# Final RMSNorm and output path reworked: transposes pipelined into the last FFN down phase, with per-token scaling at the end and output buffers moved over the activation splits

A Trainium2 kernel in raw Bass, reviewed for correctness before it was run.

## The reference

~~~python
import math
import jax, jax.numpy as jnp
from jax import lax
import numpy as np
D_MODEL = 1024
BATCH = 1
SEQ = 512
DEPTH = 2
DEC_BATCH = 8
DEC_SEQ = 1
PAST_LEN = 4096
PAGE_SIZE = 128
N_MIXERS = 2
N_RET_LAYERS = (DEPTH + N_MIXERS - 1) // N_MIXERS
N_GDN_LAYERS = DEPTH // N_MIXERS
RET_HEADS = 4
RET_DK = D_MODEL // RET_HEADS
RET_DV = 2 * RET_DK
RET_IN = 2 * RET_HEADS * RET_DK + 2 * RET_HEADS * RET_DV
RET_CHUNK = 64
ROPE_BASE = 10000.0
GDN_HEADS = 8
GDN_DK = 128
GDN_DV = 128
GDN_QKV = GDN_HEADS * (2 * GDN_DK + GDN_DV)
GDN_IN = GDN_QKV + GDN_HEADS * GDN_DV + 2 * GDN_HEADS
CONV_W = 4
GDN_CHUNK = 64
D_FF = 2816
EPS = 1e-6
kernel_name = 'retention_gdn_macaron_decode_step'
def _rmsnorm(x, g):
    xf = x.astype(jnp.float32)
    y = xf * lax.rsqrt(jnp.mean(xf * xf, axis=-1, keepdims=True) + EPS)
    return (y * g.astype(jnp.float32)).astype(x.dtype)
def _swiglu(x, w_gu, w_down):
    a, b = jnp.split(x @ w_gu, 2, axis=-1)
    return (jax.nn.silu(a) * b) @ w_down
def _l2norm(x):
    return x * lax.rsqrt(jnp.sum(x * x, axis=-1, keepdims=True) + EPS)
def _rotate(x, pos):
    theta = 1.0 / (ROPE_BASE ** jnp.linspace(0.0, 1.0, x.shape[-1] // 2, dtype=jnp.float32))
    ang = pos[:, None] * theta[None, :]
    cos = jnp.cos(ang)[None, :, None, :]
    sin = jnp.sin(ang)[None, :, None, :]
    x1 = x[..., 0::2]
    x2 = x[..., 1::2]
    return jnp.stack([x1 * cos - x2 * sin, x2 * cos + x1 * sin], axis=-1).reshape(x.shape)
def _to_chunks(x, c):
    B, T = x.shape[:2]
    n = -(-T // c)
    x = jnp.pad(x, [(0, 0), (0, n * c - T)] + [(0, 0)] * (x.ndim - 2))
    x = x.reshape((B, n, c) + x.shape[2:])
    return jnp.swapaxes(x, 2, 3)
def _from_chunks(o, T):
    B, n, H, c, e = o.shape
    return jnp.swapaxes(o, 2, 3).reshape(B, n * c, H, e)[:, :T]
def _retention(h, pos0, S0, w_in, w_out):
    f32 = jnp.float32
    B, T, _ = h.shape
    qd = RET_HEADS * RET_DK
    vd = RET_HEADS * RET_DV
    q, k, v, gate = jnp.split(h @ w_in, [qd, 2 * qd, 2 * qd + vd], axis=-1)
    pos = jnp.arange(T, dtype=f32) + pos0
    q = _rotate(q.reshape(B, T, RET_HEADS, RET_DK).astype(f32), pos)
    k = _rotate(k.reshape(B, T, RET_HEADS, RET_DK).astype(f32), pos) * (RET_DK ** -0.5)
    v = v.reshape(B, T, RET_HEADS, RET_DV).astype(f32)
    log_gamma = jnp.log(1.0 - 2.0 ** (-5.0 - jnp.arange(RET_HEADS, dtype=f32)))
    a = jnp.broadcast_to(log_gamma, (B, T, RET_HEADS))
    c = min(RET_CHUNK, T)
    qc, kc, vc, ac = _to_chunks(q, c), _to_chunks(k, c), _to_chunks(v, c), _to_chunks(a, c)
    b = jnp.cumsum(ac, axis=-1)
    causal = jnp.tril(jnp.ones((c, c), dtype=bool))
    decay = jnp.exp(jnp.where(causal, b[..., :, None] - b[..., None, :], -jnp.inf))
    P = jnp.einsum('bnhid,bnhjd->bnhij', qc, kc) * decay
    intra = jnp.einsum('bnhij,bnhje->bnhie', P, vc)
    b_last = b[..., -1:]
    q_dec = qc * jnp.exp(b)[..., None]
    k_dec = kc * jnp.exp(b_last - b)[..., None]
    c_dec = jnp.exp(b_last[..., 0])
    def step(S, xs):
        qd_, kd_, v_, cd_ = xs
        inter = jnp.einsum('bhcd,bhde->bhce', qd_, S)
        S = cd_[..., None, None] * S + jnp.einsum('bhcd,bhce->bhde', kd_, v_)
        return S, inter
    xs = (jnp.moveaxis(q_dec, 1, 0), jnp.moveaxis(k_dec, 1, 0), jnp.moveaxis(vc, 1, 0), jnp.moveaxis(c_dec, 1, 0))
    S, inter = lax.scan(step, S0.astype(f32), xs)
    o = _from_chunks(intra + jnp.moveaxis(inter, 0, 1), T)
    o = o * lax.rsqrt(jnp.mean(o * o, axis=-1, keepdims=True) + EPS)
    o = o.reshape(B, T, vd) * jax.nn.silu(gate.astype(f32))
    return o.astype(h.dtype) @ w_out, S
def _gated_delta(h, conv_buf, S0, w_in, conv_w, a_log, dt_bias, norm_w, w_out):
    f32 = jnp.float32
    B, T, _ = h.shape
    H, DK, DV = GDN_HEADS, GDN_DK, GDN_DV
    qkv, z, beta_raw, a_raw = jnp.split(h @ w_in, [GDN_QKV, GDN_QKV + H * DV, GDN_QKV + H * DV + H], axis=-1)
    xp = jnp.concatenate([conv_buf.astype(qkv.dtype), qkv], axis=1)
    new_buf = xp[:, T:]
    conv = xp[:, 0:T].astype(f32) * conv_w[0].astype(f32)
    for j in range(1, CONV_W):
        conv = conv + xp[:, j:j + T].astype(f32) * conv_w[j].astype(f32)
    qkv = jax.nn.silu(conv)
    q, k, v = jnp.split(qkv, [H * DK, 2 * H * DK], axis=-1)
    q = _l2norm(q.reshape(B, T, H, DK)) * (DK ** -0.5)
    k = _l2norm(k.reshape(B, T, H, DK))
    v = v.reshape(B, T, H, DV)
    beta = jax.nn.sigmoid(beta_raw.astype(f32))
    a = -jnp.exp(a_log.astype(f32)) * jax.nn.softplus(a_raw.astype(f32) + dt_bias.astype(f32))
    c = min(GDN_CHUNK, T)
    qc, kc, vc = _to_chunks(q, c), _to_chunks(k, c), _to_chunks(v, c)
    bc, ac = _to_chunks(beta, c), _to_chunks(a, c)
    b = jnp.cumsum(ac, axis=-1)
    diff = b[..., :, None] - b[..., None, :]
    strict = jnp.tril(jnp.ones((c, c), dtype=bool), -1)
    causal = jnp.tril(jnp.ones((c, c), dtype=bool))
    L = jnp.einsum('bnhid,bnhjd->bnhij', kc, kc) * jnp.exp(jnp.where(strict, diff, -jnp.inf)) * bc[..., :, None]
    rhs = jnp.concatenate([vc * bc[..., None], kc * (bc * jnp.exp(b))[..., None]], axis=-1)
    sol = lax.linalg.triangular_solve(L + jnp.eye(c, dtype=f32), rhs, left_side=True, lower=True, unit_diagonal=True)
    U, Wk = sol[..., :DV], sol[..., DV:]
    P = jnp.einsum('bnhid,bnhjd->bnhij', qc, kc) * jnp.exp(jnp.where(causal, diff, -jnp.inf))
    b_last = b[..., -1:]
    q_dec = qc * jnp.exp(b)[..., None]
    k_dec = kc * jnp.exp(b_last - b)[..., None]
    c_dec = jnp.exp(b_last[..., 0])
    def step(S, xs):
        qd_, kd_, u_, wk_, p_, cd_ = xs
        W = u_ - jnp.einsum('bhcd,bhde->bhce', wk_, S)
        o = jnp.einsum('bhcd,bhde->bhce', qd_, S) + jnp.einsum('bhij,bhje->bhie', p_, W)
        S = cd_[..., None, None] * S + jnp.einsum('bhcd,bhce->bhde', kd_, W)
        return S, o
    xs = tuple(jnp.moveaxis(t, 1, 0) for t in (q_dec, k_dec, U, Wk, P, c_dec))
    S, o = lax.scan(step, S0.astype(f32), xs)
    o = _from_chunks(jnp.moveaxis(o, 0, 1), T)
    o = o * lax.rsqrt(jnp.mean(o * o, axis=-1, keepdims=True) + EPS) * norm_w.astype(f32)
    o = o * jax.nn.silu(z.astype(f32).reshape(B, T, H, DV))
    return o.reshape(B, T, H * DV).astype(h.dtype) @ w_out, S, new_buf
def _trunk(x, pos0, s_ret, s_gdn, s_conv, norm_g, ffn_gu, ffn_down, ret_w_in, ret_w_out,
           gdn_w_in, gdn_conv_w, gdn_a_log, gdn_dt_bias, gdn_norm_w, gdn_w_out, final_g):
    new_ret, new_gdn, new_conv = [], [], []
    for i in range(DEPTH):
        x = x + 0.5 * _swiglu(_rmsnorm(x, norm_g[i, 0]), ffn_gu[i, 0], ffn_down[i, 0])
        hn = _rmsnorm(x, norm_g[i, 1])
        j = i // N_MIXERS
        if i % N_MIXERS == 0:
            m, s = _retention(hn, pos0, s_ret[j], ret_w_in[j], ret_w_out[j])
            new_ret.append(s.astype(s_ret.dtype))
        else:
            m, s, buf = _gated_delta(hn, s_conv[j], s_gdn[j], gdn_w_in[j], gdn_conv_w[j], gdn_a_log[j],
                                     gdn_dt_bias[j], gdn_norm_w[j], gdn_w_out[j])
            new_gdn.append(s.astype(s_gdn.dtype))
            new_conv.append(buf.astype(s_conv.dtype))
        x = x + m
        x = x + 0.5 * _swiglu(_rmsnorm(x, norm_g[i, 2]), ffn_gu[i, 1], ffn_down[i, 1])
    return _rmsnorm(x, final_g), jnp.stack(new_ret), jnp.stack(new_gdn), jnp.stack(new_conv)
def setup_inputs(seed: int = 0) -> dict:
    key = jax.random.key(seed)
    ks = jax.random.split(key, 17)
    f32 = jnp.float32
    def nrm(k, shape, scale):
        return jax.random.normal(k, shape, f32) * scale
    x_prompt = nrm(ks[0], (BATCH, SEQ, D_MODEL), 1.0)
    x_sample = nrm(ks[1], (DEC_BATCH, DEC_SEQ, D_MODEL), 1.0)
    state_ret = nrm(ks[2], (N_RET_LAYERS, DEC_BATCH, RET_HEADS, RET_DK, RET_DV), 1.0)
    state_gdn = nrm(ks[3], (N_GDN_LAYERS, DEC_BATCH, GDN_HEADS, GDN_DK, GDN_DV), 0.5)
    state_gdn_conv = nrm(ks[4], (N_GDN_LAYERS, DEC_BATCH, CONV_W - 1, GDN_QKV), 1.0)
    norm_g = 1.0 + nrm(ks[5], (DEPTH, 3, D_MODEL), 0.05)
    ffn_gu = nrm(ks[6], (DEPTH, 2, D_MODEL, 2 * D_FF), D_MODEL ** -0.5)
    ffn_down = nrm(ks[7], (DEPTH, 2, D_FF, D_MODEL), D_FF ** -0.5)
    ret_w_in = nrm(ks[8], (N_RET_LAYERS, D_MODEL, RET_IN), D_MODEL ** -0.5)
    ret_w_out = nrm(ks[9], (N_RET_LAYERS, RET_HEADS * RET_DV, D_MODEL), (RET_HEADS * RET_DV) ** -0.5)
    gdn_w_in = nrm(ks[10], (N_GDN_LAYERS, D_MODEL, GDN_IN), D_MODEL ** -0.5)
    gdn_conv_w = nrm(ks[11], (N_GDN_LAYERS, CONV_W, GDN_QKV), CONV_W ** -0.5)
    gdn_a_log = jnp.log(jax.random.uniform(ks[12], (N_GDN_LAYERS, GDN_HEADS), f32, 1.0, 16.0))
    dt = jnp.exp(jax.random.uniform(ks[13], (N_GDN_LAYERS, GDN_HEADS), f32, math.log(1e-3), math.log(1e-1)))
    gdn_dt_bias = dt + jnp.log(-jnp.expm1(-dt))
    gdn_norm_w = 1.0 + nrm(ks[14], (N_GDN_LAYERS, GDN_DV), 0.05)
    gdn_w_out = nrm(ks[15], (N_GDN_LAYERS, GDN_HEADS * GDN_DV, D_MODEL), (GDN_HEADS * GDN_DV) ** -0.5)
    final_g = 1.0 + nrm(ks[16], (D_MODEL,), 0.05)
    return {'x_prompt': x_prompt, 'x_sample': x_sample, 'state_ret': state_ret, 'state_gdn': state_gdn,
            'state_gdn_conv': state_gdn_conv, 'norm_g': norm_g, 'ffn_gu': ffn_gu, 'ffn_down': ffn_down,
            'ret_w_in': ret_w_in, 'ret_w_out': ret_w_out, 'gdn_w_in': gdn_w_in, 'gdn_conv_w': gdn_conv_w,
            'gdn_a_log': gdn_a_log, 'gdn_dt_bias': gdn_dt_bias, 'gdn_norm_w': gdn_norm_w,
            'gdn_w_out': gdn_w_out, 'final_g': final_g}
def reference(x_prompt, x_sample, state_ret, state_gdn, state_gdn_conv, norm_g, ffn_gu, ffn_down,
              ret_w_in, ret_w_out, gdn_w_in, gdn_conv_w, gdn_a_log, gdn_dt_bias, gdn_norm_w,
              gdn_w_out, final_g):
    bp = x_prompt.shape[0]
    zero_ret = jnp.zeros((N_RET_LAYERS, bp, RET_HEADS, RET_DK, RET_DV), state_ret.dtype)
    zero_gdn = jnp.zeros((N_GDN_LAYERS, bp, GDN_HEADS, GDN_DK, GDN_DV), state_gdn.dtype)
    zero_conv = jnp.zeros((N_GDN_LAYERS, bp, CONV_W - 1, GDN_QKV), state_gdn_conv.dtype)
    y_prompt, ret_p, gdn_p, conv_p = _trunk(
        x_prompt, 0.0, zero_ret, zero_gdn, zero_conv, norm_g, ffn_gu, ffn_down, ret_w_in, ret_w_out,
        gdn_w_in, gdn_conv_w, gdn_a_log, gdn_dt_bias, gdn_norm_w, gdn_w_out, final_g)
    y_sample, ret_s, gdn_s, conv_s = _trunk(
        x_sample, float(PAST_LEN), state_ret, state_gdn, state_gdn_conv, norm_g, ffn_gu, ffn_down,
        ret_w_in, ret_w_out, gdn_w_in, gdn_conv_w, gdn_a_log, gdn_dt_bias, gdn_norm_w, gdn_w_out, final_g)
    return (y_prompt, y_sample, ret_p, gdn_p, conv_p, ret_s, gdn_s, conv_s)
_drawn_inputs = setup_inputs
def setup_inputs(seed=0):
    import zlib
    import numpy as np
    out = dict(_drawn_inputs(seed))
    spreads = {}
    factors = {'gdn_norm_w': 2.707}
    for name, (base, spread) in spreads.items():
        noise = np.random.default_rng([zlib.crc32(name.encode()), seed]).standard_normal(out[name].shape)
        drawn = base * np.exp(spread * noise) if base else spread * noise
        out[name] = __import__('jax').numpy.asarray(drawn.astype(out[name].dtype))
    for name, factor in factors.items():
        out[name] = (out[name] * factor).astype(out[name].dtype)
    return out
~~~

## The kernel before

This version passed the check below.

Parts that the change does not touch are left out, as marked.

~~~python
from contextlib import ExitStack
import concourse.bass as bass
from concourse import mybir
F32 = mybir.dt.float32
F32R = mybir.dt.float32r
ALU = mybir.AluOpType
ACT = mybir.ActivationFunctionType
P = 128
D, SEQ, DEC = 1024, 512, 8
KT = D // P
NTOK = SEQ + DEC
HALF = NTOK // 2
FF = 2816
FT = FF // P
EPS = 1e-6
SLOT = 16 * P
RH, RK, RV = 4, 256, 512
RET_SCALE = RK ** -0.5
RING = 4
LOW = 32
Y_PARTS = ((0, 4), (4, 6), (6, 8))
class Steps:
    def __init__(self, names):
        self.names, self.seen = names.split(), 0
    def __call__(self, name, turn):
        return turn * len(self.names) + self.names.index(name) + 1
    def did(self, name):
        assert self.names[self.seen % len(self.names)] == name, (name, self.names[self.seen % len(self.names)])
        self.seen += 1
        return 1
RET_T = Steps("p0 p1 p23 k01 v0 v1 v2 k23 v3 vs o0 o1 b0 b1 o2 b2 b3 o3 s0 s1 n "
              "b4 b5 q0 q1 q2 q3 b6 b7 q4 q5 q6 q7 ns")
RET_V = Steps("q k pt0 pt1 pt23 k01 k23 vlo u0 w0 u1 w1 c0 c1 d0 d1 u2 w2 u3 w3 c2 c3 d2 d3 ro "
              "on0 u4 w4 u5 w5 c4 c5 d4 d5 y0 lo0 on1 u6 w6 u7 w7 c6 c7 d6 d7 y1 lo1 on2 y2 lo2 on3 "
              "os ossq rs osn ys2 yh2 yl2 y3 ys yh lo3 yl")
RET_A = Steps("g0 g1 g2 g3 v0 v1 v2 v3 vs o0 sq0 o1 sq1 o2 sq2 o3 sq3 s0 s1 root "
              "g4 g5 silu0 hi0 g6 g7 silu1 hi1 silu2 hi2 rs silu3 hi3")
RET_P = Steps("sum0 sum1 sum2 sum3")
RET_UNITS, RET_SLOTS = 20, 8
RET_SLOT_DONE = [0, 2, 4, 6, 8, 10, 12, 16, 20]
GH, GG, GC, LV = 8, 4, 4, 6
GDN_SLOTS, GDN_UNITS = 10, 24
GDN_SLOT_DONE = [0, 2, 4, 6, 8, 10, 12, 14, 16, 20, 24]
TAPS = 4
U_LEN = TAPS - 1 + SEQ + TAPS * DEC
C_LEN = U_LEN - (TAPS - 1)
TAIL = U_LEN - SEQ
FFN_WORDS = (2 + 2 * FT) * NTOK
GDN_WORDS = 24560
def pairs(before, level, late, samples=None, early={}, norm={}):
    out = []
    for p in range(2):
# ... lines 53 to 78 left out
PRE_T = Steps("cw ba tb bcol blast smp")
PRE_V = Steps("wg cw pk bf ba y m d di z w p0 p1 p2 p3 p4 p5 p6 l r sp a bcol cdl kd beb sma smb eab")
PRE_A = Steps("e na beta ebc cd kd ea")
TURN_AFTER = {n: n - 1 for n in range(1, 13)}
LENGTH_AFTER = {**{n: [n - 2] for n in range(2, 8)}, 8: [6, 7]}
SPREAD_AFTER = {(10, 1): [0], (11, 0): [1], (11, 1): [2], (12, 0): [3], (12, 1): [4, 5], (13, 0): [6], (13, 1): [7]}
SPREAD_BANK = (4, 4, 4, 4, 4, 6, 4, 6)
SPREAD_BEFORE = {1: 0, 2: 1, 3: 2, 4: 3, 6: 4, 7: 5}
GDN_T = Steps(" ".join([
# ... lines 88 to 95 left out
GDN_V = Steps(" ".join([
# ... lines 97 to 105 left out
GDN_A = Steps(" ".join([
# ... lines 107 to 111 left out
GDN_P = Steps(" ".join([
    pairs((["0 n1 l1", "1 n1 l1"], ["0 n1 l1", "1 n1 l1"]), ["l"], ["s2"], {2: ("", (0, 1), "se"), 4: ("", (2, 3), "se")})]))
class Phase:
    def __init__(self, kind, slots, units, cols, norm, index):
        self.per_slot, self.per_unit = max(slots, units) // slots, max(slots, units) // units
        self.kind, self.slots, self.units, self.cols, self.norm, self.index = kind, slots, units, cols, norm, index
# ... lines 118 to 121 left out
def plan():
# ... lines 123 to 140 left out
    return phases
def rolled(eng, n, body, peel_first=False):
    start = 0
    if peel_first:
        body(0, n == 1)
        start = 1
    if n - 1 > start:
        with eng.Fori(start, n - 1) as i:
            body(i, False)
    if n - 1 >= start:
        body(n - 1, True)
def build(nc, a, outs):
    with ExitStack() as ctx:
        def sb(name, shape, dt=F32, stack=ctx):
            return stack.enter_context(nc.sbuf_tensor(name, shape, dt))
        def sem(name):
            return ctx.enter_context(nc.semaphore(name))
        x = sb("x", [P, KT, NTOK])
        xh = sb("xh", [P, KT, NTOK], F32R)
        xl = sb("xl", [P, KT, NTOK], F32R)
        raw = sb("raw", [P, 2, SLOT])
        wh = sb("wh", [P, 2, SLOT], F32R)
        wl = sb("wl", [P, 2, SLOT], F32R)
        ident = sb("ident", [P, P])
        ones = sb("ones", [P, P])
        gains = sb("gains", [P, 56])
        gain_rows = sb("gain_rows", [56, P])
        eps = sb("eps", [P, 1])
        ssq = sb("ssq", [P, NTOK])
        sq = sb("sq", [P, 2, NTOK])
        rinv = sb("rinv", [P, NTOK])
        ps = ctx.enter_context(nc.psum_tensor("ps", [P, 8, 512], F32))
# ... lines 173 to 206 left out
        pre_landed = sem("pre_landed")
        pre_t, pre_v, pre_a = sem("pre_t"), sem("pre_v"), sem("pre_a")
        gdn_t, gdn_v, gdn_a, gdn_p = sem("gdn_t"), sem("gdn_v"), sem("gdn_a"), sem("gdn_p")
        c_landed = sem("c_landed")
        c_stored = sem("c_stored")
        g_landed = [sem(f"g_landed{n}") for n in range(RING)]
        g_stored = [sem(f"g_stored{n}") for n in range(RING)]
        gs_stored = sem("gs_stored")
        eps_set = sem("eps_set")
        rst_zero = sem("rst_zero")
        softplus_ready = sem("softplus_ready")
        y_ready, y_turned, y_out = sem("y_ready"), sem("y_turned"), sem("y_out")
        y_stored = sem("y_stored")
        phases = plan()
        def heads(ap):
            return ap.rearrange("p (h o) -> p h o", o=1).broadcast_to([P, ap.shape[1], P])
        def every(ap):
            return ap.rearrange("p (o n) -> p o n", o=1).broadcast_to([P, GG, P])
        def blocks(ap, l, odd):
            return ap.rearrange("p (m two j) -> p m two j", two=2, j=2 ** l)[:, :, odd, :]
        def flat(t):
            return t[:].rearrange("p h n -> p (h n)")
        def gather(n):
            return one_col[:, GH - 1 - n:2 * GH - 1 - n]
        def spread(n):
            return gpick[:, n:n + 1].broadcast_to([LOW + GH, P])
        def by_two(bank):
            return ps[:, bank, :].rearrange("p (h n) -> p h n", h=2)
        def by_head(bank, n=P):
            return ps[:, bank, 0:GG * n].rearrange("p (h n) -> p h n", h=GG)
        with ExitStack() as st:
# ... lines 238 to 318 left out
        gsq, roots_o, rst_o = gk, gv[0:GH, 0, :], gyl[0:LOW + GH, 1, :]
        part = {"A": slice(0, 2 * P), "B": slice(2 * P, NTOK)}
        def weighed(b):
            return (sq[:, 0, 0:RV], sq[:, 1, 0:RV], ssq[:, 0:RV], spare[:] if b < RING else osum[:])[b % RING]
        def value_bank(b):
            return b if b < RING else 4 + b % 2
        wt = ssq[:, 0:GG * DEC].rearrange("p (h b) -> p h b", h=GG)
        dg = [sq[:, n, 0:GG * P].rearrange("p (h n) -> p h n", h=GG) for n in range(2)]
        ut, negup, biglo = (gcon[:, n * P:(n + 1) * P] for n in range(3))
        levels = [gcon[:, (3 + n) * P:(4 + n) * P] for n in range(7)]
        smask = gcon[:, 10 * P:10 * P + DEC]
        with ExitStack() as st:
            yy = sb("yy", [P, KT, NTOK], stack=st)
            y_tok = sb("y_tok", [P, 4, D], stack=st)
            y_new = sb("y_new", [DEC, D], stack=st)
        with ExitStack() as st:
            gate = sb("gate", [P, NTOK], stack=st)
            up = sb("up", [P, NTOK], stack=st)
            hh = sb("hh", [P, FT, NTOK], F32R, stack=st)
            hl = sb("hl", [P, FT, NTOK], F32R, stack=st)
        block = ctx.enter_context(nc.Block())
        @block.sync
        def _(sp):
            sp.dma_start(ident[:], a["c_ident"]).then_inc(consts, 16)
            sp.dma_start(gain_rows[0:48, :], a["norm_g"].rearrange("l n (t p) -> (l n t) p", p=P)).then_inc(consts, 16)
            sp.dma_start(gain_rows[48:56, :], a["final_g"].rearrange("(t p) -> t p", p=P)).then_inc(consts, 16)
            sp.dma_start(xin[:], a["x_prompt"].rearrange("b (c p) d -> p (b c) d", p=P)).then_inc(x_landed, 16)
            sp.dma_start(xin_s[:], a["x_sample"].rearrange("b s d -> (b s) d")).then_inc(x_landed, 16)
            def tiles(s, t0, n, cols=P):
                return raw[:, s, t0 * P:t0 * P + n * cols].rearrange("p (t c) -> p t c", c=cols)
            def ret_body(ph, h):
# ... lines 350 to 353 left out
                for j in range(RET_SLOTS):
                    s, k = j % 2, ph.slot0 + RET_SLOTS * h + j
                    sp.wait_ge(w_low, k - 1)
                    if j < 6:
                        for t in (0, 4):
                            sp.dma_start(tiles(s, 2 * t, 4, 2 * P), wi[:, t:t + 4, bass.ds(starts[j], 2 * P)]).then_inc(w_landed[s], 16)
                    else:
                        for t in (0, 2):
                            src = wo[bass.ds(h, 1), :, t:t + 2, (j - 6) * 4 * P:(j - 5) * 4 * P]
                            sp.dma_start(tiles(s, 4 * t, 2, 4 * P), src.rearrange("h p t n -> p (h t) n")).then_inc(w_landed[s], 16)
            def gdn_body(ph, g):
                wi = a["gdn_w_in"][0].rearrange("(t p) n -> p t n", p=P)
                wo = a["gdn_w_out"][0].rearrange("(g t p) n -> g p t n", p=P, t=GG)
                for j in range(GDN_SLOTS):
                    s, k = j % 2, ph.slot0 + GDN_SLOTS * g + j
                    sp.wait_ge(w_low, k - 1)
                    if j < 8:
                        c = (j // 2) * D + g * GG * P + (j % 2) * 2 * P
                        for t in (0, 4):
                            sp.dma_start(tiles(s, 2 * t, 4, 2 * P), wi[:, t:t + 4, c:c + 2 * P]).then_inc(w_landed[s], 16)
                    else:
                        for t in (0, 2):
                            sp.dma_start(tiles(s, 4 * t, 2, 4 * P), wo[g, :, t:t + 2, (j - 8) * 4 * P:(j - 7) * 4 * P])\
                                .then_inc(w_landed[s], 16)
            for ph in phases:
# ... lines 379 to 382 left out
                if ph.kind == "ret":
                    with sp.Fori(0, RH) as h:
                        ret_body(ph, h)
                    continue
                def body(i, last):
                    for s in range(2):
                        k = ph.slot0 + 2 * i + s
                        if not isinstance(k, int) or k >= 2:
                            sp.wait_ge(w_low, k - 1)
                        if ph.kind == "gate_up":
                            w = a["ffn_gu"][ph.index // 2, ph.index % 2].rearrange("(t p) n -> p t n", p=P)
                            c = (2 * i + s) * P
                            sp.dma_start(tiles(s, 0, KT), w[:, :, bass.ds(c, P)]).then_inc(w_landed[s], 16)
                            sp.dma_start(tiles(s, KT, KT), w[:, :, bass.ds(c + FF, P)]).then_inc(w_landed[s], 16)
                        if ph.kind == "down":
                            w = a["ffn_down"][ph.index // 2, ph.index % 2].rearrange("(s t p) n -> p s t n", s=2, p=P)
                            sp.dma_start(tiles(s, 0, 6), w[:, s, 0:6, bass.ds(i * P, P)]).then_inc(w_landed[s], 16)
                            sp.dma_start(tiles(s, 6, 5), w[:, s, 6:11, bass.ds(i * P, P)]).then_inc(w_landed[s], 16)
                rolled(sp, ph.slots // 2, body, ph.slot0 == 0)
            for t0, t1 in Y_PARTS:
                sp.wait_ge(y_out, 2 * t1)
                for c in range(4):
                    sp.dma_start(outs[0][0, c * P:(c + 1) * P, t0 * P:t1 * P], y_tok[:, c, t0 * P:t1 * P]).then_inc(y_stored, 16)
            sp.dma_start(outs[1].rearrange("b s d -> (b s) d"), y_new[:]).then_inc(y_stored, 16)
            sp.wait_ge(y_stored, 16 * (4 * len(Y_PARTS) + 1))
        @block.gpsimd
        def _(pool):
            nc.gpsimd.memset(ones[:], 1.0).then_inc(ones_set, 1)
            nc.gpsimd.memset(eps[:], EPS).then_inc(ones_set, 1)
            def sum_squares(m):
                if m:
                    pool.wait_ge(ssq_sum, m)
                for t in range(KT):
                    pool.wait_ge(x_sq, KT * m + t + 1)
                    if t == 0:
                        nc.gpsimd.tensor_copy(ssq[:], sq[:, t % 2, :]).then_inc(x_ssq, 1)
                    else:
                        pool.wait_ge(x_ssq, KT * m + t)
                        nc.gpsimd.tensor_tensor(ssq[:], ssq[:], sq[:, t % 2, :], ALU.add).then_inc(x_ssq, 1)
            ret_in = a["state_ret"][0].rearrange("b h (p t) e -> b h p t e", t=2)
            ret_new = outs[5][0].rearrange("b h (p t) e -> b h p t e", t=2)
            ret_last = outs[2][0, 0].rearrange("h (p t) e -> h p t e", t=2)
            def ret_body(ph, h):
# ... lines 426 to 431 left out
                pool.sem_inc(pool_held, 1)
                pool.dma_start(head_c[:], a["c_head"][bass.ds(h, 1)].rearrange("h p n -> (h p) n")).then_inc(head_landed, 16)
                for b in range(RING):
                    if not first:
# ... lines 436 to 462 left out
                pool.sem_inc(pool_held, 1)
                pool.dma_start(ret_last[bass.ds(h, 1)].rearrange("h p t e -> p (h t) e"), s_out[:]).then_inc(s_out_stored, 16)
                for b in range(RING, DEC):
                    store(b)
# ... lines 467 to 481 left out
            def gdn_body(ph, g):
                T, V, A, Q = GDN_T, GDN_V, GDN_A, GDN_P
# ... lines 484 to 570 left out
        def _(pe):
# ... lines 572 to 787 left out
            def gdn_body(ph, g):
                T, V, A, Q = GDN_T, GDN_V, GDN_A, GDN_P
# ... lines 790 to 1031 left out
                    v(f"loB{t}")
                    for n in range(2):
                        if t == 0:
                            v(f"xa{6 + n}")
                        m_ = out_part(n, "B", t)
                        if t == GG - 1:
                            m_.then_inc(parts_done, 1)
                for n in range(2, KT):
                    pe.wait_ge(acc_free, ph.unit0 + GDN_UNITS * g + 16 + n - 1)
                    for t in range(GG):
                        m_ = out_part(n, "B", t)
                    m_.then_inc(parts_done, 1)
            for ph in phases:
                if ph.kind == "gdn":
                    first_units(ph, False)
                    gdn_pre(ph)
                    for g in range(2):
                        gdn_body(ph, g)
                if ph.kind == "ret":
                    ret_body(ph, 0)
                    with pe.Fori(1, RH) as h:
                        ret_body(ph, h)
                if ph.kind == "gate_up":
                    def body(i, last):
                        for s in range(2):
                            k = ph.slot0 + 2 * i + s
                            pe.wait_ge(w_low, k + 1)
                            if isinstance(i, int) and i == 0 and s == 0:
                                for t in range(KT):
# ... lines 1061 to 1063 left out
                                    for g in range(2):
                                        if t == 0 and ph.index:
                                            pe.wait_ge(acc_free, ph.unit0 + g - 1)
                                        m_ = products(g, s, 1, g * KT * P + t * P, P, xh, xl, t, t == 0, t == KT - 1)
                                        if t == KT - 1:
                                            m_.then_inc(parts_done, 1)
                                continue
                            for g in range(2):
                                u = ph.unit0 + 2 * (2 * i + s) + g
                                pe.wait_ge(acc_free, u - 1)
                                m_ = products(g, s, KT, g * KT * P, P, xh, xl, 0, True, True)
                                m_.then_inc(parts_done, 1)
                    rolled(pe, ph.slots // 2, body, True)
                if ph.kind == "down":
                    pe.wait_ge(h_low, FT * (ph.index + 1))
                    def body(i, last):
                        for q in range(2):
                            u = ph.unit0 + 2 * i + q
                            pe.wait_ge(acc_free, u - 1)
                            for s in range(2):
                                k = ph.slot0 + 4 * i + 2 * q + s
                                pe.wait_ge(w_low, k + 1)
                                m_ = products(q, s, 11, 0, P, hh, hl, 11 * s, s == 0, s == 1)
                                m_.then_inc(parts_done, 1)
                    rolled(pe, ph.units // 2, body)
            norm_sum(6)
            for t in range(KT):
                pe.wait_ge(y_ready, t + 1)
                if t >= 2:
                    pe.wait_ge(y_out, 2 * t - 2)
                b = 2 * (t % 2)
                for c in range(4):
                    nc.tensor.transpose(ps[:, b, c * P:(c + 1) * P], yy[:, t, c * P:(c + 1) * P], ident[:])
                nc.tensor.transpose(ps[0:DEC, b + 1, 0:P], yy[:, t, SEQ:NTOK], ident[:]).then_inc(y_turned, 1)
        @block.scalar
        def _(act):
            def split(ph, k, s, cols, done=None):
                act.wait_ge(w_landed[s], 16 * (k - s) + 32)
                if not isinstance(k, int) or k >= 2:
                    act.wait_ge(parts_done, ph.slot_done(k - 2) if done is None else done)
                nc.scalar.activation(wh[:, s, 0:cols], raw[:, s, 0:cols], ACT.Copy).then_inc(w_high, 1)
            def scaled(m, t, q, initial=True):
                if initial:
                    act.wait_ge(acc_free, t + 1)
                nc.scalar.activation(xh[:, t, :], x[:, t, :], ACT.Copy, scale=gains[:, KT * m + t:KT * m + t + 1]).then_inc(x_high, 1)
                if m or t >= 2:
                    act.wait_ge(x_ssq, KT * m + t - 1)
                nc.scalar.activation(sq[:, q, :], x[:, t, :], ACT.Square).then_inc(x_sq, 1)
            def root_of(m):
                act.wait_ge(ssq_sum, m + 1)
                nc.scalar.activation(halves(rinv[:]), ps[:, 6:8, 0:HALF], ACT.Sqrt, scale=1.0 / D,
                                     bias=eps[:, 0:1]).then_inc(ssq_root, 1)
            split(phases[0], 0, 0, SLOT)
            act.wait_ge(gains_ready, 1)
# ... lines 1118 to 1120 left out
            def ret_body(ph, h, last):
# ... lines 1122 to 1138 left out
                for c in range(4):
                    act.wait_ge(ret_t, RET_T(f"v{c}", h))
                    nc.scalar.activation(vtok[:, c, :], ps[:, 4 + c, :], ACT.Copy).then_inc(ret_a, RET_A.did(f"v{c}"))
                act.wait_ge(ret_t, RET_T("vs", h))
                if first:
                    act.wait_ge(vst_zero, 1)
                nc.scalar.activation(vst[0:DEC, :], ps[0:DEC, 7, :], ACT.Copy).then_inc(ret_a, RET_A.did("vs"))
                for e in range(4):
                    act.wait_ge(ret_t, RET_T(f"o{e}", h))
                    nc.scalar.activation(ro[:, e, :], ps[:, 4 + e, :], ACT.Copy).then_inc(ret_a, RET_A.did(f"o{e}"))
                    if e >= 2:
                        act.wait_ge(ret_p, RET_P(f"sum{e - 2}", h))
# ... lines 1151 to 1154 left out
                for t in range(2):
                    act.wait_ge(ret_t, RET_T(f"s{t}", h))
                    nc.scalar.activation(s_out[:, t, :], ps[:, 4 + t, :], ACT.Copy).then_inc(ret_a, RET_A.did(f"s{t}"))
                act.wait_ge(ret_t, RET_T("n", h))
                nc.scalar.activation(rinv_o[:], ps[:, 6, :], ACT.Sqrt, scale=1.0 / RV, bias=eps[:, 0:1])\
                    .then_inc(ret_a, RET_A.did("root"))
                for g in range(4):
                    for b in ((4, 5), (6, 7), (), ())[g]:
                        decay(b)
                    if g == 3:
                        act.wait_ge(ret_t, RET_T("ns", h))
                        nc.scalar.activation(rinv_s[:], ps[:, 6, 0:DEC], ACT.Sqrt, scale=1.0 / RV, bias=eps[:, 0:1])\
                            .then_inc(ret_a, RET_A.did("rs"))
                    act.wait_ge(acc_free, ph.unit0 + RET_UNITS * h + 8 + g + 1)
                    nc.scalar.activation(rg[:, g, :], rg[:, g, :], ACT.Silu).then_inc(ret_a, RET_A.did(f"silu{g}"))
                    act.wait_ge(ret_v, RET_V(f"y{g}", h))
# ... lines 1171 to 1193 left out
            def gdn_body(ph, g, last):
                T, V, A, Q = GDN_T, GDN_V, GDN_A, GDN_P
# ... lines 1196 to 1238 left out
                for p in range(2):
# ... lines 1240 to 1252 left out
                    def decays_and_rows(c, bb, ch):
                        act.wait_ge(gdn_p, Q(f"n1.{c}", g))
                        nc.scalar.activation(ch["d1"][:], ch["d1"][:], ACT.Exp, scale=-1.0).then_inc(gdn_a, A.did(f"d1.{c}"))
                        by_column(ch["kd"], bb + 1, lambda h: kdcol[:, c, h:h + 1], f"kd.{c}")
                        t_(f"vt.{c}")
# ... lines 1258 to 1263 left out
                    def middle(l, c, bb, ch):
                        t_(f"t{l}.{c}")
                        nc.scalar.activation(blocks(flat(ch["t1"]), l, 1), blocks(ps[:, bb + 3, :], l, 1), ACT.Copy).then_inc(gdn_a, A.did(f"t{l}.{c}"))
                    if p == 0:
                        decayed(*both[0])
# ... lines 1269 to 1281 left out
                    for l in range(1, LV + 1):
# ... lines 1283 to 1294 left out
                        if p and l == 4:
                            act.wait_ge(acc_free, ph.unit0 + GDN_UNITS * g + 16)
                            nc.scalar.activation(gz[:], gz[:], ACT.Silu).then_inc(gdn_a, A.did("sz"))
                    for c, bb, ch in both:
# ... lines 1299 to 1302 left out
                        if c == 2:
                            for n in range(2):
                                v(f"yzA{n}")
                                both_ = slice(2 * n, 2 * n + 2)
                                nc.scalar.activation(gyh[:, both_, part["A"]], gq[:, both_, part["A"]], ACT.Copy).then_inc(gdn_a, A.did(f"hiA{n}"))
                    for c, bb, ch in both:
                        t_(f"o.{c}")
                        nc.scalar.activation(gq[:, :, c * P:(c + 1) * P], by_head(bb + 1), ACT.Copy).then_inc(gdn_a, A.did(f"oc.{c}"))
                        if c == 0:
                            decayed(2, bb, ch)
# ... lines 1313 to 1316 left out
                    square(h, "B")
                t_("nnB3")
                root("B", ps[0:GH, 4, 0:NTOK - 2 * P])
                for h in range(GG):
                    v(f"yzB{h}")
                    nc.scalar.activation(gyh[:, h, part["B"]], gq[:, h, part["B"]], ACT.Copy).then_inc(gdn_a, A.did(f"hiB{h}"))
                for n in range(KT):
                    if n == 3:
                        split_next(9)
                    if last:
                        act.wait_ge(acc_free, ph.unit0 + GDN_UNITS * g + 16 + n + 1)
                        scaled(ph.norm, n, n % 2, False)
            for ph in phases:
                if ph.kind == "gdn":
                    root_of(ph.norm - 1)
                    for g in range(2):
                        gdn_body(ph, g, g == 1)
                if ph.kind == "ret":
                    ret_body(ph, 0, False)
                    with act.Fori(1, RH - 1) as h:
                        ret_body(ph, h, False)
                    ret_body(ph, RH - 1, True)
                if ph.kind == "gate_up":
                    def body(i, last):
                        for s in range(2):
                            k = ph.slot0 + 2 * i + s
# ... lines 1343 to 1347 left out
                            n = FT * ph.index + j
                            act.wait_ge(acc_free, ph.unit0 + 2 * j + 1)
                            nc.scalar.activation(gate[:], gate[:], ACT.Silu).then_inc(gate_ready, 1)
                            act.wait_ge(h_ready, n + 1)
                            act.sem_inc(act_held, 1)
                            nc.scalar.activation(hh[:, j, :], up[:], ACT.Copy).then_inc(h_high, 1)
                    rolled(act, ph.slots // 2, body, True)
                if ph.kind == "down":
                    def body(i, last):
                        for q in range(2):
                            for s in range(2):
                                k = ph.slot0 + 4 * i + 2 * q + s
                                cols = ph.next_cols if last and q == 1 and s == 1 else ph.cols
                                if cols:
                                    split(ph, k + 1, (s + 1) % 2, cols)
                            t = 2 * i + q
                            act.wait_ge(acc_free, ph.unit0 + t + 1)
                            act.sem_inc(act_held, 1)
                            nc.scalar.activation(xh[:, t, :], x[:, t, :], ACT.Copy,
                                                 scale=gains[:, bass.ds(KT * ph.norm + t, 1)]).then_inc(x_high, 1)
                            act.wait_ge(x_ssq, KT * ph.norm + t - 1)
                            act.sem_inc(act_held, 1)
                            nc.scalar.activation(sq[:, q, :], x[:, t, :], ACT.Square).then_inc(x_sq, 1)
                    rolled(act, ph.units // 2, body)
            root_of(6)
            for t in range(KT):
                act.wait_ge(y_turned, t + 1)
                nc.scalar.activation(y_tok[:, :, t * P:(t + 1) * P], by_head(2 * (t % 2)), ACT.Copy).then_inc(y_out, 1)
                nc.scalar.activation(y_new[:, t * P:(t + 1) * P], ps[0:DEC, 2 * (t % 2) + 1, 0:P], ACT.Copy).then_inc(y_out, 1)
        @block.vector
        def _(dve):
            def split(ph, k, s, cols):
                dve.wait_ge(w_high, k + 1)
                nc.vector.tensor_tensor(wl[:, s, 0:cols], raw[:, s, 0:cols], wh[:, s, 0:cols].bitcast(F32),
                                        ALU.subtract).then_inc(w_low, 1)
            def scaled_low(m, t):
                dve.wait_ge(x_high, KT * m + t + 1)
                nc.vector.scalar_tensor_tensor(xl[:, t, :], x[:, t, :], gains[:, bass.ds(KT * m + t, 1)],
                                               xh[:, t, :].bitcast(F32), ALU.mult, ALU.subtract).then_inc(x_low, 1)
            dve.wait_ge(gains_turned, 1)
            nc.vector.tensor_copy(gains[:], ps[:, 7, 0:56]).then_inc(gains_ready, 1)
            dve.wait_ge(gains_ready, 1)
            for t in range(KT):
# ... lines 1391 to 1400 left out
            def ret_body(ph, h, last):
# ... lines 1402 to 1407 left out
                def freed(j):
                    dve.wait_ge(acc_free, ph.unit0 + RET_UNITS * h + j + 1)
                first = isinstance(h, int) and h == 0
                V, A, T = RET_V, RET_A, RET_T
                for j, (dst, scale, name) in enumerate(((rq, 1.0, "q"), (rk, RET_SCALE, "k"))):
                    split_next(j)
                    if first and j == 0:
                        dve.wait_ge(ssq_root, ph.norm)
                        nc.vector.reciprocal(rinv[:], rinv[:]).then_inc(ssq_inv, 1)
                        dve.wait_ge(ssq_inv, ph.norm)
                        dve.wait_ge(ret_consts, 48)
                        nc.vector.tensor_tensor(cosr[:], cosr[:], rinv[:], ALU.mult).then_inc(ret_tables, 1)
                        nc.vector.tensor_tensor(sinr[:], sinr[:], rinv[:], ALU.mult).then_inc(ret_tables, 1)
                        nc.vector.tensor_copy(pick[:], pick_in[:]).then_inc(ret_tables, 1)
                        dve.wait_ge(ret_tables, 2)
# ... lines 1423 to 1434 left out
                for e in range(4):
                    if e % 2 == 0:
                        split_next(2 + e // 2)
                    arrived(4 + e)
                    nc.vector.tensor_tensor(halves(rv[:, e, :]), pair(e), halves(rinv[:]), ALU.mult).then_inc(acc_free, 1)
                dve.wait_ge(head_landed, 16 * h + 16)
                dve.wait_ge(ret_t, T("p0", h))
# ... lines 1442 to 1605 left out
            def gdn_body(ph, g, last):
                T, V, A, Q = GDN_T, GDN_V, GDN_A, GDN_P
# ... lines 1608 to 1831 left out
                for n in range(KT):
# ... lines 1833 to 1836 left out
                        split_next(9)
                    if last:
                        scaled_low(ph.norm, n)
            def mixer_stored(index):
                if index == 1:
                    for n in range(RING):
                        dve.wait_ge(s_stored[n], 32 * RH)
                    dve.wait_ge(s_out_stored, 16 * RH)
                if index == 3:
                    for n in range(RING):
                        dve.wait_ge(g_stored[n], 64)
                    dve.wait_ge(gs_stored, 32)
            for ph in phases:
                if ph.kind == "gdn":
                    gdn_pre(ph)
                    for g in range(2):
                        gdn_body(ph, g, g == 1)
                if ph.kind == "ret":
                    ret_body(ph, 0, False)
                    with dve.Fori(1, RH - 1) as h:
                        ret_body(ph, h, False)
                    ret_body(ph, RH - 1, True)
                if ph.kind == "gate_up":
                    def body(i, last):
                        for s in range(2):
                            k = ph.slot0 + 2 * i + s
                            cols = ph.next_cols if last and s == 1 else ph.cols
                            split(ph, k + 1, (s + 1) % 2, cols)
                            if isinstance(i, int) and i == 0 and s == 0:
                                dve.wait_ge(ssq_root, ph.norm + 1)
                                nc.vector.reciprocal(rinv[:], rinv[:]).then_inc(ssq_inv, 1)
                                dve.wait_ge(ssq_inv, ph.norm + 1)
                                mixer_stored(ph.index)
                            j = 2 * i + s
                            n = FT * ph.index + j
                            if not isinstance(n, int) or n > 0:
                                dve.wait_ge(h_low, n)
                            for g, t_ in ((0, gate), (1, up)):
                                dve.wait_ge(parts_done, ph.unit_done(ph.unit0 + 2 * j + g))
                                nc.vector.tensor_tensor(halves(t_[:]), pair(g), halves(rinv[:]), ALU.mult).then_inc(acc_free, 1)
                            dve.wait_ge(gate_ready, n + 1)
                            dve.wait_ge(acc_free, ph.unit0 + 2 * j + 2)
                            nc.vector.tensor_tensor(up[:], up[:], gate[:], ALU.mult).then_inc(h_ready, 1)
                            dve.wait_ge(h_high, n + 1)
                            nc.vector.tensor_tensor(hl[:, j, :], up[:], hh[:, j, :].bitcast(F32), ALU.subtract).then_inc(h_low, 1)
                    rolled(dve, ph.slots // 2, body, True)
                if ph.kind == "down":
                    def body(i, last):
                        for q in range(2):
                            for s in range(2):
                                k = ph.slot0 + 4 * i + 2 * q + s
                                cols = ph.next_cols if last and q == 1 and s == 1 else ph.cols
                                if cols:
                                    split(ph, k + 1, (s + 1) % 2, cols)
                            t = 2 * i + q
                            dve.wait_ge(parts_done, ph.unit_done(ph.unit0 + t))
                            xt = halves(x[:, t, :])
                            m_ = nc.vector.scalar_tensor_tensor(xt, pair(q), 0.5, xt, ALU.mult, ALU.add)
                            m_.then_inc(acc_free, 1)
                            scaled_low(ph.norm, t)
                    rolled(dve, ph.units // 2, body)
            dve.wait_ge(ssq_root, 7)
            nc.vector.reciprocal(rinv[:], rinv[:]).then_inc(ssq_inv, 1)
            dve.wait_ge(ssq_inv, 7)
            for t in range(KT):
                nc.vector.scalar_tensor_tensor(yy[:, t, :], x[:, t, :], gains[:, 6 * KT + t:6 * KT + t + 1], rinv[:], ALU.mult, ALU.mult)\
                    .then_inc(y_ready, 1)
_INS = ['x_prompt', 'x_sample', 'state_ret', 'state_gdn', 'state_gdn_conv', 'gdn_w_in', 'gdn_conv_w', 'gdn_a_log',
        'gdn_dt_bias', 'gdn_norm_w', 'gdn_w_out', 'norm_g', 'ffn_gu', 'ffn_down', 'ret_w_in', 'ret_w_out', 'final_g']
_OUTS = [((1, 512, 1024), 'float32'), ((8, 1, 1024), 'float32'), ((1, 1, 4, 256, 512), 'float32'),
         ((1, 1, 8, 128, 128), 'float32'), ((1, 1, 3, 3072), 'float32'), ((1, 8, 4, 256, 512), 'float32'),
         ((1, 8, 8, 128, 128), 'float32'), ((1, 8, 3, 3072), 'float32')]
def tables():
    import numpy as np
    f = np.float32
    t = {"c_ident": np.eye(P, dtype=f)}
    pick = np.zeros((LOW + DEC, DEC), f)
    for b in range(DEC):
        pick[b, b] = pick[LOW + b, b] = 1
# ... lines 1916 to 1943 left out
def kernel(**inputs):
# ... lines 1945 to 1952 left out
    for name, v in given.items():
        arrays[f"in_{name}_dram"] = v
        args[name] = nc.dram_tensor(f"in_{name}_dram", v.shape, _mybir.dt.from_np(v.dtype), kind="ExternalInput").ap()
    outs = []
    for i, (shape, dtype) in enumerate(_OUTS):
        outs.append(nc.dram_tensor(f"out_{i}_dram", shape, _mybir.dt.from_np(_np.dtype(dtype)), kind="ExternalOutput").ap())
# ... lines 1959 to 1962 left out
~~~

## The change

The output stage used to start only after the last down projection and its norm sum. Now each finished tile of `x` is multiplied by the final gain into `gate` or `up`, transposed by PE between the two weight slots of the next unit, and copied by ACT into `y_tok` and `y_new`. The inverse RMS then has tokens on partitions, so five one-column matmuls, a small square root and a reciprocal give it, and DVE and ACT scale the finished rows before five contiguous stores. In each down phase the `h_low` wait before the first slot also asks only for the first eleven hidden tiles to be split, instead of all 22.

~~~diff
--- before.py
+++ after.py
@@ -17,9 +17,8 @@
 RH, RK, RV = 4, 256, 512
 RET_SCALE = RK ** -0.5
 RING = 4
 LOW = 32
-Y_PARTS = ((0, 4), (4, 6), (6, 8))
 class Steps:
     def __init__(self, names):
         self.names, self.seen = names.split(), 0
     def __call__(self, name, turn):
@@ -155,8 +154,11 @@
             return stack.enter_context(nc.sbuf_tensor(name, shape, dt))
         def sem(name):
             return ctx.enter_context(nc.semaphore(name))
         x = sb("x", [P, KT, NTOK])
+        with ExitStack() as st:
+            y_tok = sb("y_tok", [P, 4, D], stack=st)
+            y_new = sb("y_new", [DEC, D], stack=st)
         xh = sb("xh", [P, KT, NTOK], F32R)
         xl = sb("xl", [P, KT, NTOK], F32R)
         raw = sb("raw", [P, 2, SLOT])
         wh = sb("wh", [P, 2, SLOT], F32R)
@@ -215,8 +217,9 @@
         eps_set = sem("eps_set")
         rst_zero = sem("rst_zero")
         softplus_ready = sem("softplus_ready")
         y_ready, y_turned, y_out = sem("y_ready"), sem("y_turned"), sem("y_out")
+        y_roots, y_inv, y_by_v, y_by_a = sem("y_roots"), sem("y_inv"), sem("y_by_v"), sem("y_by_a")
         y_stored = sem("y_stored")
         phases = plan()
         def heads(ap):
             return ap.rearrange("p (h o) -> p h o", o=1).broadcast_to([P, ap.shape[1], P])
@@ -327,12 +330,8 @@
         ut, negup, biglo = (gcon[:, n * P:(n + 1) * P] for n in range(3))
         levels = [gcon[:, (3 + n) * P:(4 + n) * P] for n in range(7)]
         smask = gcon[:, 10 * P:10 * P + DEC]
         with ExitStack() as st:
-            yy = sb("yy", [P, KT, NTOK], stack=st)
-            y_tok = sb("y_tok", [P, 4, D], stack=st)
-            y_new = sb("y_new", [DEC, D], stack=st)
-        with ExitStack() as st:
             gate = sb("gate", [P, NTOK], stack=st)
             up = sb("up", [P, NTOK], stack=st)
             hh = sb("hh", [P, FT, NTOK], F32R, stack=st)
             hl = sb("hl", [P, FT, NTOK], F32R, stack=st)
@@ -398,14 +397,14 @@
                             w = a["ffn_down"][ph.index // 2, ph.index % 2].rearrange("(s t p) n -> p s t n", s=2, p=P)
                             sp.dma_start(tiles(s, 0, 6), w[:, s, 0:6, bass.ds(i * P, P)]).then_inc(w_landed[s], 16)
                             sp.dma_start(tiles(s, 6, 5), w[:, s, 6:11, bass.ds(i * P, P)]).then_inc(w_landed[s], 16)
                 rolled(sp, ph.slots // 2, body, ph.slot0 == 0)
-            for t0, t1 in Y_PARTS:
-                sp.wait_ge(y_out, 2 * t1)
-                for c in range(4):
-                    sp.dma_start(outs[0][0, c * P:(c + 1) * P, t0 * P:t1 * P], y_tok[:, c, t0 * P:t1 * P]).then_inc(y_stored, 16)
+            for c, (done, n) in enumerate(((y_by_v, 1), (y_by_a, 1), (y_by_v, 2), (y_by_v, 3))):
+                sp.wait_ge(done, n)
+                sp.dma_start(outs[0][0, c * P:(c + 1) * P, :], y_tok[:, c, :]).then_inc(y_stored, 16)
+            sp.wait_ge(y_by_a, 2)
             sp.dma_start(outs[1].rearrange("b s d -> (b s) d"), y_new[:]).then_inc(y_stored, 16)
-            sp.wait_ge(y_stored, 16 * (4 * len(Y_PARTS) + 1))
+            sp.wait_ge(y_stored, 16 * 5)
         @block.gpsimd
         def _(pool):
             nc.gpsimd.memset(ones[:], 1.0).then_inc(ones_set, 1)
             nc.gpsimd.memset(eps[:], EPS).then_inc(ones_set, 1)
@@ -1040,8 +1039,16 @@
                     pe.wait_ge(acc_free, ph.unit0 + GDN_UNITS * g + 16 + n - 1)
                     for t in range(GG):
                         m_ = out_part(n, "B", t)
                     m_.then_inc(parts_done, 1)
+            def turn_y(t, q):
+                pe.wait_ge(y_ready, t + 1)
+                if not isinstance(t, int) or t >= 1:
+                    pe.wait_ge(y_out, 2 * t - 1)
+                part_ = (gate, up)[q]
+                for c in range(4):
+                    nc.tensor.transpose(ps[:, 4 + q, c * P:(c + 1) * P], part_[:, c * P:(c + 1) * P], ident[:])
+                nc.tensor.transpose(ps[0:DEC, 6 + q, 0:P], part_[:, SEQ:NTOK], ident[:]).then_inc(y_turned, 1)
             for ph in phases:
                 if ph.kind == "gdn":
                     first_units(ph, False)
                     gdn_pre(ph)
@@ -1074,28 +1081,27 @@
                                 m_ = products(g, s, KT, g * KT * P, P, xh, xl, 0, True, True)
                                 m_.then_inc(parts_done, 1)
                     rolled(pe, ph.slots // 2, body, True)
                 if ph.kind == "down":
-                    pe.wait_ge(h_low, FT * (ph.index + 1))
                     def body(i, last):
                         for q in range(2):
                             u = ph.unit0 + 2 * i + q
                             pe.wait_ge(acc_free, u - 1)
                             for s in range(2):
                                 k = ph.slot0 + 4 * i + 2 * q + s
+                                if s and ph.norm == 6 and not (isinstance(i, int) and i == 0 and q == 0):
+                                    turn_y(2 * i + q - 1, 1 - q)
                                 pe.wait_ge(w_low, k + 1)
+                                pe.wait_ge(h_low, FT * ph.index + 11 * (s + 1))
                                 m_ = products(q, s, 11, 0, P, hh, hl, 11 * s, s == 0, s == 1)
                                 m_.then_inc(parts_done, 1)
-                    rolled(pe, ph.units // 2, body)
-            norm_sum(6)
-            for t in range(KT):
-                pe.wait_ge(y_ready, t + 1)
-                if t >= 2:
-                    pe.wait_ge(y_out, 2 * t - 2)
-                b = 2 * (t % 2)
-                for c in range(4):
-                    nc.tensor.transpose(ps[:, b, c * P:(c + 1) * P], yy[:, t, c * P:(c + 1) * P], ident[:])
-                nc.tensor.transpose(ps[0:DEC, b + 1, 0:P], yy[:, t, SEQ:NTOK], ident[:]).then_inc(y_turned, 1)
+                    rolled(pe, ph.units // 2, body, ph.norm == 6)
+            turn_y(KT - 1, 1)
+            pe.wait_ge(x_ssq, KT * 7)
+            pe.wait_ge(y_out, 2 * KT - 2)
+            for c in range(4):
+                nc.tensor.matmul(ps[:, 4, c:c + 1], ssq[:, c * P:(c + 1) * P], ones[:, 0:1], start=True, stop=True)
+            nc.tensor.matmul(ps[0:DEC, 4, 4:5], ssq[:, SEQ:NTOK], ones[:, 0:1], start=True, stop=True).then_inc(ssq_sum, 1)
         @block.scalar
         def _(act):
             def split(ph, k, s, cols, done=None):
                 act.wait_ge(w_landed[s], 16 * (k - s) + 32)
@@ -1325,8 +1331,14 @@
                         split_next(9)
                     if last:
                         act.wait_ge(acc_free, ph.unit0 + GDN_UNITS * g + 16 + n + 1)
                         scaled(ph.norm, n, n % 2, False)
+            def y_copied(t, q):
+                act.wait_ge(y_turned, t + 1)
+                act.sem_inc(act_held, 1)
+                nc.scalar.activation(y_tok[:, :, bass.ds(t * P, P)], by_head(4 + q), ACT.Copy).then_inc(y_out, 1)
+                act.sem_inc(act_held, 1)
+                nc.scalar.activation(y_new[:, bass.ds(t * P, P)], ps[0:DEC, 6 + q, 0:P], ACT.Copy).then_inc(y_out, 1)
             for ph in phases:
                 if ph.kind == "gdn":
                     root_of(ph.norm - 1)
                     for g in range(2):
@@ -1360,21 +1372,26 @@
                                 cols = ph.next_cols if last and q == 1 and s == 1 else ph.cols
                                 if cols:
                                     split(ph, k + 1, (s + 1) % 2, cols)
                             t = 2 * i + q
+                            if ph.norm == 6 and not (isinstance(t, int) and t == 0):
+                                y_copied(t - 1, 1 - q)
                             act.wait_ge(acc_free, ph.unit0 + t + 1)
-                            act.sem_inc(act_held, 1)
-                            nc.scalar.activation(xh[:, t, :], x[:, t, :], ACT.Copy,
-                                                 scale=gains[:, bass.ds(KT * ph.norm + t, 1)]).then_inc(x_high, 1)
+                            if ph.norm < 6:
+                                act.sem_inc(act_held, 1)
+                                nc.scalar.activation(xh[:, t, :], x[:, t, :], ACT.Copy,
+                                                     scale=gains[:, bass.ds(KT * ph.norm + t, 1)]).then_inc(x_high, 1)
                             act.wait_ge(x_ssq, KT * ph.norm + t - 1)
                             act.sem_inc(act_held, 1)
                             nc.scalar.activation(sq[:, q, :], x[:, t, :], ACT.Square).then_inc(x_sq, 1)
-                    rolled(act, ph.units // 2, body)
-            root_of(6)
-            for t in range(KT):
-                act.wait_ge(y_turned, t + 1)
-                nc.scalar.activation(y_tok[:, :, t * P:(t + 1) * P], by_head(2 * (t % 2)), ACT.Copy).then_inc(y_out, 1)
-                nc.scalar.activation(y_new[:, t * P:(t + 1) * P], ps[0:DEC, 2 * (t % 2) + 1, 0:P], ACT.Copy).then_inc(y_out, 1)
+                    rolled(act, ph.units // 2, body, ph.norm == 6)
+            y_copied(KT - 1, 1)
+            act.wait_ge(ssq_sum, 7)
+            nc.scalar.activation(rinv[:, 0:4], ps[:, 4, 0:4], ACT.Sqrt, scale=1.0 / D, bias=eps[:, 0:1]).then_inc(y_roots, 1)
+            nc.scalar.activation(rinv[0:DEC, 4:5], ps[0:DEC, 4, 4:5], ACT.Sqrt, scale=1.0 / D, bias=eps[0:DEC, 0:1]).then_inc(y_roots, 1)
+            act.wait_ge(y_inv, 2)
+            nc.scalar.activation(y_tok[:, 1, :], y_tok[:, 1, :], ACT.Copy, scale=rinv[:, 1:2]).then_inc(y_by_a, 1)
+            nc.scalar.activation(y_new[:], y_new[:], ACT.Copy, scale=rinv[0:DEC, 4:5]).then_inc(y_by_a, 1)
         @block.vector
         def _(dve):
             def split(ph, k, s, cols):
                 dve.wait_ge(w_high, k + 1)
@@ -1845,8 +1862,12 @@
                 if index == 3:
                     for n in range(RING):
                         dve.wait_ge(g_stored[n], 64)
                     dve.wait_ge(gs_stored, 32)
+            def y_scaled(t, q):
+                if not isinstance(t, int) or t >= 2:
+                    dve.wait_ge(y_turned, t - 1)
+                nc.vector.tensor_scalar((gate, up)[q][:], x[:, t, :], gains[:, bass.ds(6 * KT + t, 1)], None, ALU.mult).then_inc(y_ready, 1)
             for ph in phases:
                 if ph.kind == "gdn":
                     gdn_pre(ph)
                     for g in range(2):
@@ -1892,16 +1913,21 @@
                             dve.wait_ge(parts_done, ph.unit_done(ph.unit0 + t))
                             xt = halves(x[:, t, :])
                             m_ = nc.vector.scalar_tensor_tensor(xt, pair(q), 0.5, xt, ALU.mult, ALU.add)
                             m_.then_inc(acc_free, 1)
-                            scaled_low(ph.norm, t)
-                    rolled(dve, ph.units // 2, body)
-            dve.wait_ge(ssq_root, 7)
-            nc.vector.reciprocal(rinv[:], rinv[:]).then_inc(ssq_inv, 1)
-            dve.wait_ge(ssq_inv, 7)
-            for t in range(KT):
-                nc.vector.scalar_tensor_tensor(yy[:, t, :], x[:, t, :], gains[:, 6 * KT + t:6 * KT + t + 1], rinv[:], ALU.mult, ALU.mult)\
-                    .then_inc(y_ready, 1)
+                            if ph.norm < 6:
+                                scaled_low(ph.norm, t)
+                            else:
+                                dve.wait_ge(acc_free, ph.unit0 + t + 1)
+                                y_scaled(t, q)
+                    rolled(dve, ph.units // 2, body, ph.norm == 6)
+            dve.wait_ge(y_roots, 2)
+            nc.vector.reciprocal(rinv[:, 0:4], rinv[:, 0:4]).then_inc(y_inv, 1)
+            nc.vector.reciprocal(rinv[0:DEC, 4:5], rinv[0:DEC, 4:5]).then_inc(y_inv, 1)
+            dve.wait_ge(y_inv, 2)
+            dve.wait_ge(y_out, 2 * KT)
+            for c in (0, 2, 3):
+                nc.vector.tensor_scalar(y_tok[:, c, :], y_tok[:, c, :], rinv[:, c:c + 1], None, ALU.mult).then_inc(y_by_v, 1)
 _INS = ['x_prompt', 'x_sample', 'state_ret', 'state_gdn', 'state_gdn_conv', 'gdn_w_in', 'gdn_conv_w', 'gdn_a_log',
         'gdn_dt_bias', 'gdn_norm_w', 'gdn_w_out', 'norm_g', 'ffn_gu', 'ffn_down', 'ret_w_in', 'ret_w_out', 'final_g']
 _OUTS = [((1, 512, 1024), 'float32'), ((8, 1, 1024), 'float32'), ((1, 1, 4, 256, 512), 'float32'),
          ((1, 1, 8, 128, 128), 'float32'), ((1, 1, 3, 3072), 'float32'), ((1, 8, 4, 256, 512), 'float32'),
~~~

## The check

The check is the build for the chip, then a run in the instruction-level simulator with its race detector on. The run must end, and the outputs must be finite and agree with the reference within bounds. The ways it can end:

A. it passes
B. a data race: two accesses to the same memory (SBUF, PSUM or DRAM) that nothing orders, a PSUM bank conflict among them
C. a semaphore race: a wait that different increments can meet, or an increment or clear that is not ordered with a wait and can change what the wait sees
D. deadlock or hang: instructions wait on each other for ever, whether the build finds the cycle, the simulator stops, or the run times out
E. NaN or inf turns up in an output or on the way
F. wrong values: finite, but they differ from the reference by more than the check allows
G. a read of memory that was never written or still holds another tile's data, or an access out of bounds
H. the build refuses the kernel: no space, an operand or instruction that the hardware rules do not allow, or a check of the builder such as low-precision accumulation
I. the chip stops the program with an error

## The review, before the run

**Output buffers over xh/xl.** `y_tok` (16384 bytes per partition) and `y_new` (4096) are allocated and released just before `xh` and `xl` (16640 each). `y_tok` therefore lies in `xh`, and `y_new` covers the end of `xh` and the head of `xl`. The last readers of `xh`/`xl` are the PE matmuls of the fourth gate_up phase. ACT first writes `y_tok` after `act.wait_ge(y_turned, t + 1)`, and PE issues those transposes after the matmuls. The `xh` and `xl` writes of the last down phase are skipped under `if ph.norm < 6`. Safe.

**gate/up reuse.** Tile t uses `(gate, up)[t % 2]`. DVE overwrites it for t >= 2 after `dve.wait_ge(y_turned, t - 1)`, so `turn_y(t-2)` has finished reading. Parity agrees: PE calls `turn_y(2 * i + q - 1, 1 - q)`, and ACT uses the same pair. Earlier ACT reads of `gate` and `up` are covered by `gate_ready` and `h_high`. The read of `x` just written on DVE has its own wait, `acc_free >= unit0 + t + 1`.

**PSUM.** The down products use the accumulator pairs 0–3, as before. Transposes use banks 4+q and 6+q. Reuse at t needs 2t-2 counts of `y_out`; the code waits for 2t-1, which is stronger. The norm matmuls write bank 4 after `y_out >= 14`, so tiles 0–6 are copied out. Tile 7 is in banks 5 and 7, so ACT may still be reading it. Several `start=True` matmuls in one bank clear written-bits and not data (Trainium skill, "PSUM — Partial Sum Buffer"); nothing accumulates there, so all five columns survive.

**Deadlock, step t.**
- ACT does the splits of slots 2t+1 and 2t+2 before `y_copied(t-1)`. The second split needs only slot 2t, which PE finishes before `turn_y(t-1)`.
- `turn_y(t-1)` needs `y_ready >= t` (DVE step t-1) and `y_out >= 2t-3` (ACT step t-1).
- ACT step t-1 needs `y_turned >= t-1`, which PE gives at step t-1.
- DVE step t needs `y_turned >= t-1`, the same event.

Every edge goes backward, so there is no cycle. At the end, `turn_y(7)` needs `y_out >= 13`, which ACT step 7 supplies.

**Loop peeling.** With n = 4, the peeled form runs trip 0, a loop over 1 and 2, and trip 3. PE skips `turn_y` only at t = 0, and ACT skips `y_copied` only there. Tiles 0–6 are turned inside the loop and tile 7 after it: 8 counts of `y_turned`, 16 of `y_out`.

**Early start on hidden tiles.** Slot s reads tiles 11s to 11s+10 and waits for `FT * ph.index + 11 * (s + 1)`. DVE counts `h_low` in tile order after `h_high`, so both `hh` and `hl` are ready. Accumulator reuse is still held by `acc_free >= u - 1`.

**Tail.** `x_ssq` reaches 8*7 = 56 and `ssq_sum` reaches 7. `y_roots` and `y_inv` get two each, `y_by_v` three, `y_by_a` two. SP pairs chunk 0 with `y_by_v` 1, chunk 1 with `y_by_a` 1, and chunks 2 and 3 with `y_by_v` 2 and 3, matching DVE's `(0, 2, 3)`. Five stores give 80.

**Least trust.** ACT rescales `y_tok[:, 1, :]` and `y_new` in place without waiting on its own `y_out`. The chain is copy, then Sqrt on ACT (`y_roots`), DVE (`y_inv`), ACT. It holds because ACT is a strict FIFO (Trainium skill, "TensorE: Matmul & The Clock Gate") and the waited Sqrt comes after the copies. The older code already counts several increments from one engine in order, as with `ret_tables`.

**Layout and numerics.** `ssq` as the stationary operand against a ones column gives one sum per token on that token's partition, matching `y_tok[:, c, :]`. Gain columns 48–55 are `final_g`. Scaling after the transpose is the same fp32 product in another order. All columns of `y_tok` and `y_new` are written before being scaled. Dynamic ACT operands keep the `act_held` step.

Chances: A 86, B 5, C 2, D 2, E 0.5, F 1.5, G 1, H 2, I 0.

Forecast: A.

## The result

The version passed the check. It also gave the right result on a Trainium2 chip.

## Why

The version passed the build, the simulator with its race detector, and a run on a chip. The explanations below come from reading the code. No variant with a line left out was run.

**x read after its own update.** In the last down phase DVE updates `x[:, t, :]` and then `y_scaled` reads it on the same engine. In the other phases, `scaled_low` waits on `x_high`, and ACT raises that only after its own `acc_free` wait, so the update has finished. The new branch does not call `scaled_low`. It restores the order with `dve.wait_ge(acc_free, ph.unit0 + t + 1)`. Without that line no wait between the write and the read would cover the write; the `y_turned` wait in `y_scaled` concerns an earlier tile (not run).

**First tile.** PE and ACT handle tile t-1 during step t, so step 0 must do nothing for it. Their guards ask `isinstance(i, int) and i == 0` and `isinstance(t, int) and t == 0`. These hold only if trip 0 is built outside `Fori`, hence `rolled(pe, ph.units // 2, body, ph.norm == 6)` and the same on ACT. With four trips, trip 0 covers tiles 0 and 1, the loop covers 2 to 5, and the last trip covers 6 and 7. Left rolled from 0, PE would call `turn_y(-1, 1)` (not run).

**gate, up and banks 4 to 7.** Tile t overwrites the buffer of tile t-2. DVE waits `y_turned >= t - 1`, so the transposes of tiles 0 to t-2 are complete. PE reuses banks 4+q and 6+q after `y_out >= 2t-1`. Two copies per tile make 2t-2 sufficient. A bound of 2t-3 would by its own count cover the large copy of tile t-2 and not its `y_new` copy out of bank 6+q (not run). Why the author's bound is one above 2t-2 is not settled.

**Bank 4 at the end.** The column matmuls wait for `y_out >= 14`, which is tiles 0 to 6 copied. Tile 6 was in banks 4 and 6. Tile 7 is in 5 and 7, so its copies may still run without touching bank 4. The five columns are separate groups in one bank and none accumulates, so a later `start=True` costs nothing.

**y_tok and y_new over xh and xl.** `y_tok` takes 16384 bytes, inside the 16640 of `xh`. `y_new` takes the last 256 bytes of `xh` and the start of `xl`. The last matmuls that read them are in the fourth gate_up phase. PE issues the first transpose later, and ACT's first copy waits for its `y_turned`. The writes of `xh` and `xl` in this phase are skipped by `if ph.norm < 6`. Kept, they would overwrite finished output columns (not run).

**Early start of down.** Slot s reads hidden tiles 11s to 11s+10. `pe.wait_ge(h_low, FT * ph.index + 11 * (s + 1))` covers exactly those, and each `h_low` comes after the tile's `h_high`.

**No cycle.** In step t PE finishes slot 2t before `turn_y(t-1)`. ACT's second split in step t waits on PE only for that slot, so ACT reaches `y_copied(t-1)`. `turn_y(t-1)` needs `y_out >= 2t-3`, given by ACT in step t-1. It also needs `y_ready >= t`, given by DVE in step t-1.

**Tail.** ACT's in-place scaling follows `y_inv >= 2`. DVE raises that after `y_roots >= 2`, and ACT raises `y_roots` after all its copies. DVE's own scaling waits for `y_out >= 16`.

The definitions of `slot_done`, `pair` and `act_held` are in left-out lines. That they fit the new code rests on the pass.

## On a chip

A simulator pass does not by itself show that an engine sees its own earlier writes on silicon: the Trainium skill, "VectorE: DVE Perf Modes", reports stale same-engine reads on trn2 where no semaphore stood between two DVE ops. Here the code puts waits at `y_scaled` and before ACT's in-place scaling, and the chip run gave the right result; how often it was run is not shown.

## The review in hindsight

The forecast was right. The deciding steps were the step-by-step list of PE, ACT and DVE edges, and the count that tile 7 uses banks 5 and 7 while the column matmuls use bank 4 after `y_out >= 14`. The review also noticed that `y_scaled` has its own `acc_free` wait. It did not say that this wait replaces one formerly inherited through `x_high`.

One phrase is loose. The review writes "the same fp32 product in another order". The removed line multiplied `x` by `gains` and then by `rinv`, and the new code also applies the gain first and the inverse root last. What changed is where the transpose stands and how the root is produced, with the transpose now between the two products. This does not affect the forecast.

The place named as least trusted, ACT's rescaling without a wait on `y_out`, was rightly closed through `y_roots` and `y_inv`.

## What to carry to other kernels

When a change drops a step on one engine, look for waits that other engines had borrowed from it, and check that each is stated again; a same-engine read after write on the Vector engine needs one too. When a loop body handles the previous tile, check that the first trip is really peeled on every engine that tests for it. For output buffers laid over older ones, compute the byte ranges, then name the last reader and any writer still active in the new phase.
